# A change to a kernel

A Trainium2 kernel in raw Bass. Each change is traced through the code before it is run; then its result is given, and at the end why.

## The inputs

From the reference program:

~~~python
D_MODEL = 1024
BATCH = 1
SEQ = 256
DEPTH = 4
N_MIXERS = 3
N_SSD = (DEPTH + 2) // 3
N_SC = (DEPTH + 1) // 3
N_NA = DEPTH // 3
SSD_EXPAND = 2
SSD_D_INNER = SSD_EXPAND * D_MODEL
SSD_HEAD_DIM = 64
SSD_HEADS = SSD_D_INNER // SSD_HEAD_DIM
SSD_GROUPS = 8
SSD_STATE = 128
SSD_CONV = 5
SSD_CHUNK = 128
SSD_CONV_DIM = SSD_D_INNER + 2 * SSD_GROUPS * SSD_STATE
SSD_IN_DIM = SSD_D_INNER + SSD_CONV_DIM + 2 * SSD_HEADS
DT_MIN = 1e-3
DT_MAX = 1e-1
SC_CONV = 3
GRID_W = 64
NA_HEADS = 16
NA_HEAD_DIM = D_MODEL // NA_HEADS
NA_WIN_ROWS = 8
NA_WIN_COLS = 16
NA_QCOL_BLOCK = 16
NA_KEY_COLS = NA_QCOL_BLOCK + NA_WIN_COLS
FFN_DIM = 4 * D_MODEL
EPS = 1e-5
kernel_name = 'hybrid_ssd_shortconv_natten_encoder'
~~~

The reference program's inputs, by name, type and shape:

~~~text
x: float32 [1, 256, 1024]
ln_mix_g: float32 [4, 1024]
ln_mix_b: float32 [4, 1024]
ln_ffn_g: float32 [4, 1024]
ln_ffn_b: float32 [4, 1024]
ffn_w_in: float32 [4, 1024, 4096]
ffn_w_out: float32 [4, 4096, 1024]
ssd_w_in: float32 [2, 1024, 6208]
ssd_conv_w: float32 [2, 5, 4096]
ssd_conv_b: float32 [2, 4096]
ssd_dt_bias: float32 [2, 2, 32]
ssd_a_log: float32 [2, 2, 32]
ssd_d: float32 [2, 32]
ssd_norm_w: float32 [2, 2048]
ssd_w_out: float32 [2, 2048, 1024]
sc_w_in: float32 [1, 1024, 3072]
sc_conv_w: float32 [1, 3, 1024]
sc_w_out: float32 [1, 1024, 1024]
na_w_qkv: float32 [1, 1024, 3072]
na_rpb: float32 [1, 16, 15, 31]
na_w_out: float32 [1, 1024, 1024]
~~~

## The kernel

This version passes the check below. Parts that the changes do not touch are left out, as marked.

~~~python
from contextlib import ExitStack
import concourse.bass as bass
from concourse import mybir
F32 = mybir.dt.float32
F32R = mybir.dt.float32r
ALU = mybir.AluOpType
ACT = mybir.ActivationFunctionType
AX = mybir.AxisListType
P = 128
D = 1024
SEQ = 256
NT = SEQ // P
KT = D // P
DEPTH = 4
ALPHA = (2.0 * DEPTH) ** 0.25
EPS = 1e-5
FFN = 4 * D
DI = 2 * D
HD = 64
HEADS = DI // HD
G = 8
NST = 128
HPG = HEADS // G
TAPS = 5
CONV_DIM = DI + 2 * G * NST
CT = CONV_DIM // P
GW = DI // G
SC_TAPS = 3
GRID_W = 64
ROWS = SEQ // GRID_W
NAH = 16
NAD = D // NAH
WIN_R, WIN_C = 8, 16
RPB_R, RPB_C = 2 * WIN_R - 1, 2 * WIN_C - 1
BLOCK_HEADS = 4
UNIT = 2048
COLS = UNIT // KT
RAW = 3
SPLIT = 4
# ... lines 40 to 46 stand in the diff
LAYERS = [("ssd", 0), ("conv", 0), ("attn", 0), ("ssd", 1)]
def plan_units(layers):
    units, subs = [], []
    def add(names, kind, j, b):
        names[(kind, b)] = len(units)
        units.append((kind, j, b))
    for i, (kind, j) in enumerate(layers):
        names = {}
        if kind == "ssd":
            for g in range(G + 2):
                if g < G - 1:
                    add(names, "z", j, g)
                if g == 0:
                    add(names, "dt", j, 0)
                if g < G:
                    add(names, "bc", j, g)
                    add(names, "x", j, g)
                if g == G - 1:
                    add(names, "z", j, g)
                if g >= 2:
                    add(names, "so", j, g - 2)
        elif kind == "conv":
            for b in range(5):
                if b < 4:
                    for what in ("cc", "ch", "cb"):
                        add(names, what, j, b)
                if b >= 1:
                    add(names, "co", j, b - 1)
        else:
            for b in range(6):
                if b < 4:
                    for what in ("v", "q", "k"):
                        add(names, what, j, b)
                if b >= 2:
                    add(names, "no", j, b - 2)
        subs.append((kind, j, names))
        names = {}
        for b in range(FFN // COLS + MLP_LAG):
            if b < FFN // COLS:
                add(names, "fi", i, b)
            if b >= MLP_LAG:
                add(names, "fo", i, b - MLP_LAG)
        subs.append(("ffn", i, names))
# ... lines 90 to 93 left out
def build(nc, x, ln_mix_g, ln_mix_b, ln_ffn_g, ln_ffn_b, ffn_w_in, ffn_w_out, ssd_w_in, ssd_conv_w,
# ... lines 95 to 98 left out
    def weight_parts(u):
        kind, j, b = units[u]
        def cols(w, c0, n):
            return w[j].rearrange("(k p) n -> p k n", p=P)[:, :, c0:c0 + n]
        if kind == "dt":
            return [(cols(ssd_w_in, DI + CONV_DIM, 2 * HEADS), 0, 2 * HEADS)], KT, 2 * HEADS
        if kind == "bc":
            return [(cols(ssd_w_in, 2 * DI + b * NST, NST), 0, NST),
                    (cols(ssd_w_in, 2 * DI + (G + b) * NST, NST), NST, 2 * NST)], KT, COLS
        start = {"x": (ssd_w_in, DI), "z": (ssd_w_in, 0), "fi": (ffn_w_in, 0),
                 "cb": (sc_w_in, 0), "cc": (sc_w_in, D), "ch": (sc_w_in, 2 * D),
                 "q": (na_w_qkv, 0), "k": (na_w_qkv, D), "v": (na_w_qkv, 2 * D)}
        if kind in start:
            w, c0 = start[kind]
            return [(cols(w, c0 + b * COLS, COLS), 0, COLS)], KT, COLS
        w = {"so": ssd_w_out, "co": sc_w_out, "no": na_w_out, "fo": ffn_w_out}[kind]
        return [(w[j].rearrange("(k p) n -> p k n", p=P)[:, 2 * b:2 * b + 2, :], 0, D)], 2, D
    with ExitStack() as ctx:
# ... lines 117 to 123 left out
        xT = sb("xT", [P, KT, 2, SEQ], F32R)
# ... lines 125 to 129 left out
        sc_rows = E[0:KT, 1, 0:SC_TAPS * P].rearrange("c (q p) -> c q p", p=P)
# ... lines 131 to 134 left out
        conv = sb("conv", [P, 2, 2, SEQ])
# ... lines 136 to 144 left out
        sc_par = sb("sc_par", [P, SC_TAPS, KT])
        dt_bias = sb("dt_bias", [P, n_ssd, 2 * HEADS])
        a_neg = sb("a_neg", [P, n_ssd, 2 * HEADS])
        skip = sb("skip", [P, n_ssd, HEADS])
        dts = sb("dts", [P, NT, 2 * HEADS])
        dtt = xsT[:, :, :, :].rearrange("p a b c -> p (a b c)")[:, 0:6 * NT * 2 * HEADS].rearrange(
            "p (q t c) -> p q t c", q=6, t=NT)
        cs = sb("cumsum", [P, NT, 2 * HEADS])
        ncs = sb("neg_cumsum", [P, NT, 2 * HEADS])
        csT = sb("cumsum_rows", [2 * HEADS, SEQ])
# ... lines 155 to 159 left out
        rows_dram = nc.dram_tensor("cumsum_dram", [n_ssd, 2 * HEADS, SEQ], F32, kind="Internal").ap()
# ... lines 161 to 176 left out
        xt_high, xt_low = sem("xt_high"), sem("xt_low")
# ... lines 178 to 207 left out
        out_units = [u for u, (kind, _, _) in enumerate(units) if kind in ("so", "co", "no", "fo")]
        in_units = [u for u in range(len(units)) if u not in out_units]
        extra = [names[("fi", HEAD_UNITS - 1)] for kind, _, names in subs if kind == "ffn"]
        acc_of = {u: A[k % 2] for k, u in enumerate(u for u in in_units if u not in extra)}
        acc_of.update({u: Y[0][0] for u in extra})
        inner_of = {}
        last_unit = [max(names.values()) for _, _, names in subs]
        def ahead_of_norm(s, t):
            return last_unit[s] + AHEAD_OF_NORM[subs[s][0]][t]
        block = ctx.enter_context(nc.Block())
        def load_parameters(engine, j, landed):
# ... lines 219 to 224 left out
            engine.dma_start(dt_bias[:, j, :], ssd_dt_bias[j:j + 1].rearrange("a b c -> a (b c)")
                             .to_broadcast([P, 2 * HEADS])).then_inc(landed, 16)
            engine.dma_start(a_neg[:, j, :], ssd_a_log[j:j + 1].rearrange("a b c -> a (b c)")
                             .to_broadcast([P, 2 * HEADS])).then_inc(landed, 16)
            engine.dma_start(skip[:, j, :], ssd_d[j:j + 1].to_broadcast([P, HEADS])).then_inc(landed, 16)
# ... lines 230 to 252 left out
        def _(pool):
# ... lines 254 to 285 left out
            for s, (kind, j, names) in enumerate(subs):
                load_gain_bias(s)
                if kind == "ssd":
# ... lines 289 to 291 left out
                    def load_decays(g):
# ... lines 293 to 296 left out
                        for q, (off, width) in enumerate(E_PART):
                            back = q in (1, 2)
                            l0 = P if q == 3 else 0
                            r0 = (HEADS if back else 0) + g * HPG
                            src = rows[r0:r0 + HPG, l0:l0 + width]
                            src = bass.AP(src.tensor, src.offset, [[0, P], [SEQ, HPG], [1, width]])
                            pool.dma_start(slot[:, :, off:off + width], src).then_inc(e_landed[n % 2], 16)
                    def mask_decays(g):
# ... lines 305 to 307 left out
                        for q, (off, sign) in enumerate(((0, 1), (256, -1), (384 + P, -1), (640, 1))):
# ... lines 309 to 316 left out
                    def scale_xs(g):
# ... lines 318 to 321 left out
                        per_head = [[2 * HEADS, NT], [1, HPG], [0, HD]]
                        times_heads(xs_fwd, n, spread(dts[:, 0, g * HPG:(g + 1) * HPG], per_head))
                        c = HEADS + g * HPG
# ... lines 325 to 351 left out
                if kind == "attn":
                    def mask_bias(h):
                        pool.wait_ge(bias_landed[h % 4], 16 * ROWS * (h // 4 + 1))
                        edge = GRID_W - WIN_C
                        for half in range(2):
                            v = bias_b[h % 4][64 * half:64 * half + 64, :].rearrange("p (a c) -> p a c", c=GRID_W)
                            own(nc.gpsimd.affine_select(out=v[:, :, 0:edge], in_=v[:, :, 0:edge], compare_op=ALU.is_ge,
                                                        fill=GONE, base=WIN_C // 2 - GRID_W + 1,
                                                        pattern=[[0, 2 * ROWS], [1, edge]], channel_multiplier=1))
                            ins = nc.gpsimd.affine_select(out=v[:, :, WIN_C:], in_=v[:, :, WIN_C:], compare_op=ALU.is_ge,
                                                          fill=GONE, base=GRID_W - 1 + WIN_C // 2 - 1 - WIN_C,
                                                          pattern=[[0, 2 * ROWS], [-1, edge]], channel_multiplier=-1)
                        ins.then_inc(bias_masked, 1)
                    for h in range(NAH):
                        if h >= 4:
                            pool.wait_ge(s_biased, h - 3)
                        if h == 0:
                            pool.wait_ge(par_turned, n_ssd + 1)
                            if s:
                                pool.wait_ge(ln_out, 4 * s)
                        for r in range(ROWS):
                            src = bass.AP(na_rpb.tensor, na_rpb.offset + (h * RPB_R + WIN_R - 1 - r) * RPB_C
                                          + WIN_C - GRID_W, [[1, GRID_W], [RPB_C, ROWS], [1, GRID_W]])
                            c0 = (r // 2) * SEQ
                            dst = bias_b[h % 4][64 * (r % 2):64 * (r % 2) + 64, c0:c0 + SEQ]
                            pool.dma_start(dst.rearrange("p (a b) -> p a b", a=ROWS), src).then_inc(bias_landed[h % 4], 16)
                        if h >= 1:
                            mask_bias(h - 1)
                    mask_bias(NAH - 1)
                ln_power(s)
        @block.tensor
        def _(pe):
            acc_freed = []
            inn_freed = []
            n = dict.fromkeys(["conv", "z", "mlp", "op", "grp", "silu", "sc", "qkv", "head", "dt", "opu"], 0)
            def acc_bank(freed_by):
                k = len(acc_freed)
                if k >= 2:
                    pe.wait_ge(*acc_freed[k - 2])
                acc_freed.append(freed_by)
                return A[k % 2]
            def inner_bank(key, freed_by):
                k = len(inn_freed)
                inner_of[key] = I[k % 2]
                if k >= 2:
                    pe.wait_ge(*inn_freed[k - 2])
                inn_freed.append(freed_by)
                return I[k % 2]
            def weights(u):
# ... lines 401 to 421 stand in the diff
                                                  stop=(k == KT - 1 and part == 2))
                return mm
            def used(mm):
                mm.then_inc(w_used, 1)
            FORM = {"bc": features, "x": features, "z": tokens, "dt": tokens, "fi": features, "cb": features,
                    "cc": features, "ch": features, "q": features, "k": features, "v": tokens}
            def freed_by(kind):
                if kind in ("bc", "x"):
                    n["conv"] += 1
                    return pad_filled, n["conv"]
                if kind == "z":
                    n["z"] += 1
                    return silu_done, silu_count("z", n["z"] - 1)
                if kind == "dt":
                    n["dt"] += 1
                    return dt_biased, n["dt"]
                if kind == "fi":
                    n["mlp"] += 1
                    return relu_done, n["mlp"]
                if kind in ("q", "k", "v"):
                    n["qkv"] += 1
                    return qkv_done, n["qkv"]
# ... lines 444 to 459 stand in the diff
            def turn_x(s, t):
                for half in range(2):
                    if s:
                        pe.wait_ge(ln_out, 4 * (s - 1) + 2 * t + half + 1)
                    else:
                        pe.wait_ge(x_landed[t], 16)
                        pe.wait_ge(consts, 1)
                    bank = inner_bank(("xt", s, t, half), (xt_low, 4 * s + 2 * t + half + 1))
                    for q in range(4):
                        c = (4 * half + q) * P
                        mm = nc.tensor.transpose(bank[:, q * P:(q + 1) * P], xs[:, t, c:c + P], ident[:, :])
                    mm.then_inc(xt_turned, 1)
            def early_turn(s):
                return 0 < s < len(subs) and subs[s - 1][0] == "ffn"
            def head_units(s, us):
                banks = {}
                if s == 0:
                    turn_x(s, 0)
                for t in range(NT):
                    if s == 0 and t + 1 < NT:
# ... lines 480 to 489 stand in the diff
                pe.wait_ge(op_low, o + 1)
                for t in ts:
                    if first and s:
                        pe.wait_ge(y_free, 2 * (s - 1) + t + 1)
                    for k in ks:
                        for low, w in ((0, wh), (0, wl), (1, wh)):
                            for c in range(2):
                                mm = nc.tensor.matmul(Y[t][c][:, :], opT[:, o % ACTS, low, k, t * P:(t + 1) * P],
                                                      w[:, k * D + c * 512:k * D + (c + 1) * 512],
                                                      start=(first and k == 0 and low == 0 and w is wh),
                                                      stop=(last and k == 1 and low == 1))
                return mm
            def out_unit(s, u, first=False, between=None):
                o = n["opu"]
                n["opu"] += 1
                if between:
                    out_part(s, u, o, first, False, [0])
                    out_part(s, u, o, first, False, [1], [0])
                    between()
                    out_part(s, u, o, first, False, [1], [1]).then_inc(w_used, 1)
                else:
                    out_part(s, u, o, first, False, range(NT)).then_inc(w_used, 1)
            def tail(s, us, first=False):
                o = n["opu"]
                n["opu"] += len(us)
                for t in range(NT):
                    for i, u in enumerate(us):
                        mm = out_part(s, u, o + i, first and i == 0, i == len(us) - 1, [t])
                        if t == NT - 1:
                            mm.then_inc(w_used, 1)
                        if t == NT - 1 and early_turn(s + 1) and i == len(us) - 2:
                            turn_x(s + 1, 0)
                    if t == 0:
                        mm.then_inc(y_ready, 1)
            def turn_parameters():
                for n_dmas, landed in zip(n_par_dmas, par_landed):
                    pe.wait_ge(landed, 16 * n_dmas)
                pe.wait_ge(consts, 2)
                for j in range(n_ssd):
                    bank = inner_bank(("par", j), (par_done, 2 * (j + 1)))
                    for q in range(TAPS + 2):
                        rows = CT if q <= TAPS else DI // P
                        mm = nc.tensor.transpose(bank[:, q * CT:q * CT + rows], ssd_rows[0:rows, j, q, :], ident[0:rows, 0:rows])
                    mm.then_inc(par_turned, 1)
                bank = inner_bank(("par", n_ssd), (par_done, 2 * n_ssd + 1))
                for q in range(SC_TAPS):
                    mm = nc.tensor.transpose(bank[:, q * KT:(q + 1) * KT], sc_rows[:, q, :], ident[0:KT, 0:KT])
                mm.then_inc(par_turned, 1)
            for s, (kind, j, names) in enumerate(subs):
                if kind == "ffn":
                    last = FFN // COLS - 1
                    head_units(s, [names[("fi", b)] for b in range(HEAD_UNITS)])
                    for b in range(HEAD_UNITS, last + 1):
                        project(names[("fi", b)], range(NT))
                        for q in {HEAD_UNITS: range(HEAD_UNITS - 1), HEAD_UNITS + 1: [HEAD_UNITS - 1]}.get(b, []):
# ... lines 545 to 547 left out
                            for c in range(2):
                                for t in range(NT):
                                    mm = nc.tensor.transpose(bank[:, c * SEQ + t * P:c * SEQ + (t + 1) * P],
                                                             conv[:, o % 2, t, c * P:(c + 1) * P], ident[:, :])
# ... lines 552 to 557 left out
                elif kind == "ssd":
# ... lines 559 to 563 left out
                    def cumsum():
# ... lines 565 to 567 left out
                        H = HEADS
                        for t, c, terms in ((0, 0, ((prefix, 0),)), (0, H, ((suffix, 0), (ones, 1))),
                                            (1, 0, ((ones, 0), (prefix, 1))), (1, H, ((suffix, 1),))):
                            for i, (m, src) in enumerate(terms):
# ... lines 572 to 574 left out
                    def cumsum_rows():
                        pe.wait_ge(cs_copied, n0 // G + 1)
                        bank = inner_bank(("cs_rows", j), (cs_rows, n0 // G + 1))
                        for t in range(NT):
                            mm = nc.tensor.transpose(bank[0:2 * HEADS, t * P:(t + 1) * P], cs[:, t, :], ident[:, :])
# ... lines 580 to 598 left out
                    def scan(g):
# ... lines 600 to 603 left out
                        for h in range(HPG):
                            e = E[:, m % 2, h * E_HEAD:(h + 1) * E_HEAD]
                            c0, c1 = h * HD, GW + h * HD
                            for t, terms in ((0, ((0, xs_fwd, c0), (256, xs_bwd, c0), (384, xs_bwd, c1))),
                                             (1, ((P, xs_fwd, c0), (640, xs_fwd, c1), (384 + P, xs_bwd, c1)))):
                                for q, (c, v, cv) in enumerate(terms):
# ... lines 610 to 615 left out
                        bank = inner_bank(("op", o), (op_low, o + 1))
                        for c in range(2):
                            for t in range(NT):
                                mm = nc.tensor.transpose(bank[:, c * SEQ + t * P:c * SEQ + (t + 1) * P],
                                                         gate[:, t * GW + c * P:t * GW + (c + 1) * P], ident[:, :])
                        mm.then_inc(op_turned, 1)
                    project(names[("bc", 0)], range(NT))
                    cumsum()
                    cumsum_rows()
                    project(names[("x", 0)], range(NT))
                    for i in range(1, G - 1):
                        project(names[("z", i)], range(NT))
                        turn_xs(i - 1)
                        if i == 2:
                            project(names[("bc", i)], range(NT))
                        if i >= 2:
                            scan(i - 2)
                        state_products(i - 1)
                        if i != 2:
                            project(names[("bc", i)], range(NT))
                        if i > 2:
                            turn_gated(i - 2)
                        project(names[("x", i)], range(NT))
                        if i == 2:
                            turn_gated(i - 2)
                        if i >= 2:
                            out_unit(s, names[("so", i - 2)], first=(i == 2))
                    project(names[("bc", G - 1)], range(NT))
                    turn_xs(G - 2)
                    scan(G - 3)
                    state_products(G - 2)
                    project(names[("x", G - 1)], range(NT))
                    turn_gated(G - 3)
                    project(names[("z", G - 1)], range(NT))
                    scan(G - 2)
                    turn_xs(G - 1)
                    out_unit(s, names[("so", G - 3)], between=lambda: state_products(G - 1))
                    turn_gated(G - 2)
                    scan(G - 1)
                    out_unit(s, names[("so", G - 2)], between=lambda: turn_gated(G - 1))
                    tail(s, [names[("so", G - 1)]])
                    n["op"] += G
                elif kind == "conv":
# ... lines 659 to 665 stand in the diff
                            out_unit(s, names[("co", b - 1)], first=(b == 1))
                    tail(s, [names[("co", 2)], names[("co", 3)]])
                else:
                    head_units(s, [names[("v", 0)]])
                    def scores(h):
                        blk, hh = h // BLOCK_HEADS, h % BLOCK_HEADS
                        pe.wait_ge(qkv_done, 3 * blk + 3)
                        bank = inner_bank(("s", h), (s_biased, h + 1))
                        rows, c = slice(64 * (hh % 2), 64 * (hh % 2) + 64), (hh // 2) * SEQ
                        for t in range(NT):
                            mm = nc.tensor.matmul(bank[:, t * SEQ:(t + 1) * SEQ],
                                                  tri_a[rows, blk % 3, c + t * P:c + (t + 1) * P],
                                                  tri_b[rows, blk % 3, c:c + SEQ], start=True, stop=True)
                        mm.then_inc(s_ready, 1)
                    def turn_probs(h):
                        pe.wait_ge(p_done, h + 1)
                        bank = inner_bank(("pt", h), (pt_done, h + 1))
                        for k in range(NT):
                            for t in range(NT):
                                mm = nc.tensor.transpose(bank[:, k * SEQ + t * P:k * SEQ + (t + 1) * P],
                                                         prob_b[h % 2][:, t * SEQ + k * P:t * SEQ + (k + 1) * P], ident[:, :])
                        mm.then_inc(pt_ready, 1)
                    def mix_values(h):
                        blk, hh = h // BLOCK_HEADS, h % BLOCK_HEADS
                        pe.wait_ge(pt_done, h + 1)
                        bank = inner_bank(("o", h), (o_done, h + 1))
                        for t in range(NT):
                            for k in range(NT):
                                mm = nc.tensor.matmul(bank[:, t * NAD:(t + 1) * NAD],
                                                      probT_b[h % 2][:, k * SEQ + t * P:k * SEQ + (t + 1) * P],
                                                      tri_c[:, blk % 3, k * COLS + hh * NAD:k * COLS + (hh + 1) * NAD],
                                                      start=(k == 0), stop=(k == NT - 1))
                        mm.then_inc(o_ready, 1)
                    def turn_out(blk):
                        o = n["op"]
                        n["op"] += 1
                        pe.wait_ge(o_done, BLOCK_HEADS * (blk + 1))
                        bank = inner_bank(("op", o), (op_low, o + 1))
                        for c in range(2):
                            for t in range(NT):
                                mm = nc.tensor.transpose(bank[:, c * SEQ + t * P:c * SEQ + (t + 1) * P],
                                                         o_b[blk % 2][:, t * COLS + c * P:t * COLS + (c + 1) * P], ident[:, :])
                        mm.then_inc(op_turned, 1)
                    for b in range(6):
                        for k in range(4):
# ... lines 711 to 713 left out
                            if k < 3 and b < 4 and (b or k):
                                project(names[("vqk"[k], b)], range(NT))
# ... lines 716 to 718 left out
                                mix_values(h - 1)
                            if 0 <= h < NAH:
                                turn_probs(h)
                            if k == 1 and b >= 2:
                                turn_out(b - 2)
                    tail(s, [names[("no", 2)], names[("no", 3)]])
                if kind in ("ffn", "conv"):
                    n["op"] += FFN // COLS if kind == "ffn" else 4
        def reversed_rows(bank):
            ap = bank[:, :]
            return bass.AP(ap.tensor, ap.offset + GRID_W - 1, [list(ap.ap[0]), [GRID_W, 2 * ROWS], [-1, GRID_W]])
        def grid_rows(ap):
            return ap.rearrange("p a b -> p (a b)").rearrange("p (a c) -> p a c", c=GRID_W)
        def tap(j, q, ct):
            return ssd_par[:, j, q, ct:ct + 1]
        def channel_tiles(kind, g):
            return (2 * g, 2 * g + 1) if kind == "x" else (2 * G + g, 3 * G + g)
        @block.scalar
        def _(act):
            load_parameters(act, 0, par_landed[0])
            n = dict.fromkeys(["split", "step", "op", "turned", "grp", "conv", "th", "mlp"], 0)
            def split_to(last):
                while n["split"] <= min(last, len(units) - 1):
                    u = n["split"]
                    n["split"] += 1
                    _, k, c = weight_parts(u)
                    act.wait_ge(raw_landed[u % RAW], 32 * (u // RAW + 1))
                    if u >= SPLIT:
                        act.wait_ge(w_used, u - SPLIT + 1)
                    nc.scalar.activation(w_high[:, u % SPLIT, 0:k * c], raw[:, u % RAW, 0:k * c],
                                         ACT.Copy).then_inc(w_high_done, 1)
            def result(u):
                split_to(u + 3)
                act.wait_ge(w_used, u + 1)
                return acc_of[u]
            def operand(o):
                if o >= ACTS:
                    act.wait_ge(w_used, out_units[o - ACTS] + 1)
                return opT[:, o % ACTS, 0, :, :]
            def operand_high(o, ready, count):
                act.wait_ge(ready, count)
                nc.scalar.activation(operand(o), conv[:, o % 2, :, :], ACT.Copy).then_inc(op_high, 1)
            for s, (kind, j, names) in enumerate(subs):
                for t in range(NT):
                    if s:
                        split_to(ahead_of_norm(s - 1, t))
                        split_to(last_unit[s - 1] + 1)
                    for half in range(2):
                        act.wait_ge(xt_turned, 4 * s + 2 * t + half + 1)
                        bank = inner_of[("xt", s, t, half)]
                        nc.scalar.activation(xT[:, 4 * half:4 * half + 4, 0, t * P:(t + 1) * P],
                                             bank[:, :].rearrange("p (k c) -> p k c", k=4), ACT.Copy).then_inc(xt_high, 1)
                    if not s:
                        split_to(t)
                if kind == "ffn":
                    blocks = FFN // COLS
                    for b in range(blocks + 1):
                        if b < blocks:
                            o = n["op"] + b
                            bank = result(names[("fi", b)])
                            if o >= 2:
                                act.wait_ge(op_low, o - 1)
                            nc.scalar.activation(conv[:, o % 2, :, :], views(bank[:, :]), ACT.Relu).then_inc(relu_done, 1)
                        if b >= 1:
                            split_to(names[("fi", min(b + 1, blocks - 1))] + 2)
                            m = n["mlp"]
                            n["mlp"] += 1
                            o = n["op"] + b - 1
                            if b > HEAD_UNITS:
                                operand_high(o, square_done, m + 1)
                            else:
                                n["turned"] += 1
                                act.wait_ge(op_turned, n["turned"])
                                nc.scalar.activation(operand(o), views(inner_of[("op", o)][:, :]), ACT.Copy).then_inc(op_high, 1)
                    n["op"] += blocks
                elif kind == "ssd":
                    n0 = n["grp"]
                    n["grp"] += G
                    mixer = n0 // G
                    def start_conv(kind, g):
                        c = n["conv"]
                        n["conv"] += 1
                        bank = result(names[(kind, g)])
                        if c >= 2:
                            act.wait_ge(taps_done, 2 * (c - 1))
                        nc.scalar.activation(pad[:, c % 2, :, 2:2 + SEQ], views(bank[:, :]), ACT.Copy).then_inc(pad_filled, 1)
                        act.wait_ge(pad_filled, c + 1)
                        if c >= 2:
                            act.wait_ge(silu_done, silu_count("x" if c % 2 else "bc", (c - 2) // 2))
                        for q, ct in enumerate(channel_tiles(kind, g)):
                            nc.scalar.activation(conv[:, c % 2, q, :], pad[:, c % 2, q, 0:SEQ], ACT.Identity,
                                                 bias=tap(j, TAPS, ct), scale=tap(j, 0, ct)).then_inc(first_tap, 1)
                    def tanh_of(src, scale):
# ... lines 812 to 816 left out
                    def conv_tanh():
                        c = n["conv"] - 1
                        act.wait_ge(taps_done, 2 * (c + 1))
                        tanh_of(conv[:, c % 2, :, :].rearrange("p a b -> p (a b)"), 1.0)
                    def decays(g, heads):
                        m = n0 + g
                        act.wait_ge(e_masked, m + 1)
                        for h in heads:
                            for q, (off, width) in enumerate(E_PART):
                                col = (HEADS if q in (1, 2) else 0) + g * HPG + h
                                e = E[:, m % 2, h * E_HEAD + off:h * E_HEAD + off + width]
# ... lines 828 to 860 left out
                    if s == 0:
                        split_to(3)
# ... lines 863 to 872 left out
                    split_to(names[("dt", 0)] + 3)
# ... lines 874 to 878 left out
                    split_to(names[("bc", 0)] + 3)
                    act.wait_ge(cs_copied, mixer + 1)
                    nc.scalar.activation(ncs[:, :, :], inner_of[("cs", j)][:, 0:NT * 2 * HEADS]
# ... lines 882 to 889 left out
                    for i in range(1, G - 1):
                        z_tanh(i)
                        copy_xs(i - 1)
                        if i > 2:
                            squares(i - 2)
                            split_to(names[("bc", i)] + 3)
# ... lines 896 to 930 left out
                    split_to(names[("so", G - 1)] + 2)
# ... lines 932 to 935 left out
                elif kind == "conv":
                    for b in range(5):
                        if b < 4:
                            bank = result(names[("cc", b)])
# ... lines 940 to 942 left out
                        if b >= 1:
                            split_to(names[("cb", b - 1)] + 3)
                            operand_high(n["op"], sc_gated, b)
                            n["op"] += 1
                else:
# ... lines 948 to 955 left out
                    def scale_out(h):
# ... lines 957 to 961 left out
                        for t in range(NT):
                            c = t * COLS + hh * NAD
# ... lines 964 to 991 left out
            split_to(len(units) - 1)
        @block.vector
        def _(dve):
            n = dict.fromkeys(["split", "step", "op", "turned", "grp", "conv", "th", "mlp"], 0)
# ... lines 996 to 1004 left out
            def split_to(last):
                while n["split"] <= min(last, len(units) - 1):
                    u = n["split"]
                    n["split"] += 1
                    _, k, c = weight_parts(u)
                    dve.wait_ge(raw_landed[u % RAW], 32 * (u // RAW + 1))
                    dve.wait_ge(w_high_done, u + 1)
                    if u >= SPLIT:
                        dve.wait_ge(w_used, u - SPLIT + 1)
                    V.tensor_tensor(w_low[:, u % SPLIT, 0:k * c], raw[:, u % RAW, 0:k * c],
                                    f(w_high[:, u % SPLIT, 0:k * c]), ALU.subtract).then_inc(w_low_done, 1)
            def result(u):
                split_to(u + 3)
                dve.wait_ge(w_used, u + 1)
                return acc_of[u]
            def operand(o):
                if o >= ACTS:
                    dve.wait_ge(w_used, out_units[o - ACTS] + 1)
                return opT[:, o % ACTS, 1, :, :], f(opT[:, o % ACTS, 0, :, :])
            def operand_low(o, src):
                dve.wait_ge(op_high, o + 1)
                low, high = operand(o)
                V.tensor_tensor(low, src, high, ALU.subtract).then_inc(op_low, 1)
            def norm(s, t):
                split_to(ahead_of_norm(s, t))
                if t == 0:
                    dve.wait_ge(y_ready, s + 1)
                else:
                    dve.wait_ge(w_used, last_unit[s] + 1)
                halves = [xs[:, t, c * 512:(c + 1) * 512] for c in range(2)]
                a = step(V.scalar_tensor_tensor(out=halves[0], in0=halves[0], scalar=ALPHA, in1=Y[t][0][:, :],
                                                op0=ALU.mult, op1=ALU.add))
                V.scalar_tensor_tensor(out=halves[1], in0=halves[1], scalar=ALPHA, in1=Y[t][1][:, :],
                                       op0=ALU.mult, op1=ALU.add).then_inc(y_free, 1)
                after(a)
                V.bn_stats(stats[:, 0, :], halves[0])
                dve.wait_ge(y_free, 2 * s + t + 1)
                chain(V.bn_stats(stats[:, 1, :], halves[1]))
                chain(V.bn_aggr(mv[:, :], stats[:, :, :]))
                V.tensor_scalar(small[:, t:t + 1], mv[:, 1:2], EPS, None, ALU.add).then_inc(var_done, 1)
                dve.wait_ge(gb_landed, 32 * (s + 1))
                cents = []
                for c in range(2):
                    cents.append(step(V.scalar_tensor_tensor(out=halves[c], in0=halves[c], scalar=mv[:, 0:1],
                                                             in1=gb[:, 0, c * 512:(c + 1) * 512],
                                                             op0=ALU.subtract, op1=ALU.mult)))
                dve.wait_ge(rstd_done, 2 * s + t + 1)
                for c in range(2):
                    after(cents[c])
                    V.scalar_tensor_tensor(out=halves[c], in0=halves[c], scalar=small[:, 2 + t:3 + t],
                                           in1=gb[:, 1, c * 512:(c + 1) * 512],
                                           op0=ALU.mult, op1=ALU.add).then_inc(ln_out, 1)
            for s, (kind, j, names) in enumerate(subs):
                for t in range(NT):
                    if s:
                        norm(s - 1, t)
                        split_to(last_unit[s - 1] + 1)
                    for half in range(2):
                        m = 4 * s + 2 * t + half + 1
                        dve.wait_ge(xt_high, m)
                        dst = xT[:, 4 * half:4 * half + 4, :, t * P:(t + 1) * P]
                        V.tensor_tensor(dst[:, :, 1, :], inner_of[("xt", s, t, half)][:, :].rearrange("p (k c) -> p k c", k=4),
                                        f(dst[:, :, 0, :]), ALU.subtract).then_inc(xt_low, 1)
                    if not s:
                        split_to(t)
                if kind == "ffn":
                    def turned_low(o):
                        dve.wait_ge(op_turned, n["turned"] + 1)
                        n["turned"] += 1
                        operand_low(o, views(inner_of[("op", o)][:, :]))
                    for b in range(FFN // COLS):
                        o = n["op"]
                        n["op"] += 1
                        m = n["mlp"]
                        n["mlp"] += 1
                        result(names[("fi", b)])
                        dve.wait_ge(relu_done, m + 1)
                        V.tensor_tensor(conv[:, o % 2, :, :], conv[:, o % 2, :, :], conv[:, o % 2, :, :],
                                        ALU.mult).then_inc(square_done, 1)
                        if b + 1 < FFN // COLS:
                            split_to(names[("fi", b + 1)] + 2)
                        if 1 <= b <= HEAD_UNITS:
                            turned_low(o - 1)
                        if b >= HEAD_UNITS:
                            dve.wait_ge(square_done, m + 1)
                            operand_low(o, conv[:, o % 2, :, :])
                elif kind == "ssd":
                    n0 = n["grp"]
                    n["grp"] += G
                    mixer = n0 // G
                    def time_constants():
                        bank = result(names[("dt", 0)])
                        cols = 2 * HEADS
                        V.tensor_tensor(dtt[:, 0, :, :], bank[:, 0:NT * cols].rearrange("p (t c) -> p t c", t=NT),
                                        spread(dt_bias[:, j, :], [[0, NT], [1, cols]]), ALU.add).then_inc(dt_biased, 1)
                        dve.wait_ge(dt_exp, mixer + 1)
                        v, w1, e, r, r2, a = (dtt[:, q, :, :] for q in range(6))
                        chain(V.tensor_scalar(w1, e, 2.0, None, ALU.add))
                        chain(V.reciprocal(w1, w1))
                        chain(V.tensor_tensor(r, e, w1, ALU.mult))
                        chain(V.tensor_tensor(r2, r, r, ALU.mult))
                        chain(V.tensor_scalar(e, r2, 1.0 / 15, None, ALU.mult))
                        for q in (13, 11, 9, 7, 5, 3):
# ... lines 1108 to 1114 left out
                    def taps(kind, g):
                        c = n["conv"]
                        n["conv"] += 1
                        split_to(names[(kind, g)] + 3)
                        dve.wait_ge(first_tap, 2 * (c + 1))
                        done = [0, 0]
                        for q in range(1, TAPS):
                            for i, ct in enumerate(channel_tiles(kind, g)):
                                if q > 1:
                                    after(done[i])
                                y = conv[:, c % 2, i, :]
# ... lines 1126 to 1131 left out
                        return conv[:, c % 2, :, :].rearrange("p a b -> p (a b)")
# ... lines 1133 to 1147 left out
                    def decayed_products(g):
# ... lines 1149 to 1152 left out
                        for q, (off, width) in enumerate(E_PART):
                            l0 = (q // 2) * SEQ + (P if q == 3 else 0)
                            v = slot[:, :, off:off + width]
                            ins = V.tensor_tensor(v, v, spread(inner_of[("cb", m)][:, l0:l0 + width],
                                                               [[0, HPG], [1, width]]), ALU.mult)
# ... lines 1158 to 1169 left out
                    if s == 0:
                        split_to(3)
# ... lines 1172 to 1179 left out
                        V.tensor_copy(sc_par[:, :, :], inner_of[("par", n_ssd)][:, 0:SC_TAPS * KT]
                                      .rearrange("p (a b) -> p a b", b=KT)).then_inc(par_done, 1)
# ... lines 1182 to 1201 left out
                    split_to(names[("bc", 0)] + 3)
                    dve.wait_ge(cs_acc, mixer + 1)
                    V.tensor_copy(cs[:, :, :], inner_of[("cs", j)][:, 0:NT * 2 * HEADS]
                                  .rearrange("p (t c) -> p t c", t=NT)).then_inc(cs_copied, 1)
                    dve.wait_ge(cs_turned, mixer + 1)
                    V.tensor_copy(csT[:, :], inner_of[("cs_rows", j)][0:2 * HEADS, 0:SEQ]).then_inc(cs_rows, 1)
# ... lines 1208 to 1235 left out
                    split_to(names[("so", G - 1)] + 2)
# ... lines 1237 to 1240 left out
                elif kind == "conv":
                    for b in range(4):
# ... lines 1243 to 1253 left out
                        for q in range(SC_TAPS):
                            for i in range(2):
                                ct = 2 * b + i
                                y, src, w = conv[:, o % 2, i, :], pad[:, b % 2, i, 1 + q:1 + q + SEQ], sc_par[:, q, ct:ct + 1]
# ... lines 1258 to 1265 left out
                        V.tensor_tensor(conv[:, o % 2, :, :], conv[:, o % 2, :, :], views(bank[:, :]),
                                        ALU.mult).then_inc(sc_gated, 1)
                        dve.wait_ge(sc_gated, b + 1)
                        operand_low(o, conv[:, o % 2, :, :])
                else:
                    for b in range(6):
                        for k in range(4):
# ... lines 1273 to 1285 left out
                            if k < 3 and b < 4:
                                split_to(names[("vqk"[k], b)] + 3)
# ... lines 1288 to 1317 left out
~~~

## The check

Each version is built for the chip and then run in the instruction-level simulator with its race detector on. The run must end, and the outputs must be finite and agree with the reference within bounds. A version can fail by a data race, a semaphore race, a deadlock, NaN or inf, wrong values, a read of memory that it has not written, or a refusal by the build. The simulator fills memory that was never written with NaN and refuses most reads of bytes that still belong to an earlier tile.

## Change 1, to the kernel above

~~~diff
--- before.py
+++ after.py
@@ -40,7 +40,7 @@
 ACTS = 4
 HEAD_UNITS = 3
 MLP_LAG = 4
-AHEAD_OF_NORM = {"ffn": (0, 2), "ssd": (3, 3), "conv": (2, 3), "attn": (2, 3)}
+AHEAD_OF_NORM = {"ffn": (0, 1), "ssd": (3, 3), "conv": (2, 3), "attn": (2, 3)}
 E_HEAD = 768
 E_PART = [(0, 256), (256, 128), (384, 256), (640, 128)]
 GONE = -3.0e38
@@ -401,21 +401,28 @@
                 pe.wait_ge(w_high_done, u + 1)
                 pe.wait_ge(w_low_done, u + 1)
                 return w_high[:, u % SPLIT, :], w_low[:, u % SPLIT, :]
-            def features(u, bank, ts):
+            def x_half(s, t, half):
+                pe.wait_ge(xt_high, 4 * s + 2 * t + half + 1)
+                pe.wait_ge(xt_low, 4 * s + 2 * t + half + 1)
+            def features(u, bank, ts, arriving):
                 wh, wl = weights(u)
                 span = slice(ts[0] * P, (ts[-1] + 1) * P)
                 for c in range(2):
                     for k in range(KT):
+                        if arriving and c == 0 and k % (KT // 2) == 0:
+                            x_half(*arriving, k // (KT // 2))
                         col = k * COLS + c * P
                         for part, (w, low) in enumerate(((wh, 0), (wh, 1), (wl, 0))):
                             mm = nc.tensor.matmul(bank[:, c * SEQ:(c + 1) * SEQ][:, span], w[:, col:col + P],
                                                   xT[:, k, low, span], start=(k == 0 and part == 0),
                                                   stop=(k == KT - 1 and part == 2))
                 return mm
-            def tokens(u, bank, ts, width):
+            def tokens(u, bank, ts, arriving, width):
                 wh, wl = weights(u)
                 for t in ts:
                     for k in range(KT):
+                        if arriving and k % (KT // 2) == 0:
+                            x_half(*arriving, k // (KT // 2))
                         for part, (w, low) in enumerate(((wh, 0), (wh, 1), (wl, 0))):
                             mm = nc.tensor.matmul(bank[:, t * width:(t + 1) * width], xT[:, k, low, t * P:(t + 1) * P],
                                                   w[:, k * width:(k + 1) * width], start=(k == 0 and part == 0),
@@ -444,16 +451,16 @@
                 n["sc"] += 1
                 c = (n["sc"] - 1) // 3 + 1
                 return {"cc": sc_c, "ch": sc_prod, "cb": sc_gated}[kind], c
-            def project(u, ts, bank=None):
+            def project(u, ts, bank=None, arriving=None):
                 kind = units[u][0]
                 if bank is None:
                     freed = freed_by(kind)
                     bank = Y[0][0] if u in extra else acc_bank(freed)
                 form = tokens if kind == "fi" and units[u][2] < HEAD_UNITS else FORM[kind]
                 if form is features:
-                    mm = features(u, bank, ts)
+                    mm = features(u, bank, ts, arriving)
                 else:
-                    mm = tokens(u, bank, ts, 2 * HEADS if kind == "dt" else COLS)
+                    mm = tokens(u, bank, ts, arriving, 2 * HEADS if kind == "dt" else COLS)
                 if ts[-1] == NT - 1:
                     used(mm)
                 return bank
@@ -480,10 +487,8 @@
                         turn_x(s, t + 1)
                     if s and (t or not early_turn(s)):
                         turn_x(s, t)
-                    pe.wait_ge(xt_high, 4 * s + 2 * t + 2)
-                    pe.wait_ge(xt_low, 4 * s + 2 * t + 2)
-                    for u in us:
-                        banks[u] = project(u, [t], banks.get(u))
+                    for i, u in enumerate(us):
+                        banks[u] = project(u, [t], banks.get(u), arriving=(s, t) if i == 0 else None)
             def out_part(s, u, o, first, last, ts, ks=range(2)):
                 wh, wl = weights(u)
                 pe.wait_ge(op_high, o + 1)
@@ -659,7 +664,7 @@
                     head_units(s, [])
                     for b in range(5):
                         if b < 4:
-                            project(names[("cc", b)], range(NT))
+                            project(names[("cc", b)], range(NT), arriving=None if b else (s, NT - 1))
                             project(names[("ch", b)], range(NT))
                             project(names[("cb", b)], range(NT))
                         if 1 <= b < 3:
~~~

### Trace

**Step 1. Inventory.**
- Hunk 1: `AHEAD_OF_NORM["ffn"]` goes from (0, 2) to (0, 1). It sets how far `split_to` runs on scalar and vector before the norm that follows an ffn (w_high, w_low, w_high_done, w_low_done).
- Hunk 2: new `x_half`, waiting on xt_high and xt_low per half. `features` and `tokens` take `arriving` and call it at k = 0 and k = 4.
- Hunk 3: `project` passes `arriving` on.
- Hunk 4: `head_units` drops the two waits for both halves. The first unit of each t now carries them.
- Hunk 5: conv's `cc` block 0 gets arriving = (s, 1), since `head_units(s, [])` has no unit to carry the waits.

**Step 2. Numbers.** COLS = 256. Units per ssd: 8 z, 1 dt, 8 bc, 8 x, 8 so = 33. ffn: 16 + 16 = 32. conv: 12 + 4 = 16. attn: 16. Ranges:
- s0: 0-32
- s1: 33-64
- s2 (conv): 65-80
- s3: 81-112
- s4 (attn): 113-128
- s5: 129-160
- s6 (ssd): from 161, with z0 = 161, dt = 162, bc0 = 163, x0 = 164

**Step 3. Does a matmul read an xT half too early?** For `tokens` at t, k = 0 waits for 4s+2t+1 and k = 4 for 4s+2t+2. Half 0 fills k 0..3 and half 1 fills k 4..7, as `xT[:, 4 * half:4 * half + 4, ...]` says. High and low are both awaited. A second head unit has no wait of its own, but PE takes it after the first unit's k = 4 wait, so both halves are present. In `features` the waits stand at c == 0, and c == 1 follows them. Closed.

**Step 4. Conv at s = 2.** `cc` 0 spans both tokens tiles. Its waits are 4·2+2+1 = 11 at k = 0 and 12 at k = 4. Counts 9 and 10 (t = 0) lie below 11, and each counter's increments come from one engine in order, so t = 0 is covered too. With b > 0 `arriving` is None, after the wait for 12. Closed by `arriving=None if b else (s, NT - 1)`.

**Step 5. Do the removed waits protect an inner bank?** The turns at t = 1 take I[k % 2] through `inner_bank`, which waits on the xt_low count of the bank's user two turns back. Scalar's read precedes vector's, because vector waits xt_high before incrementing xt_low. The bank guard survives the removal.
Can scalar overwrite xT while PE still reads it? The writes wait for xt_turned from a transpose issued after the old matmuls. The Trainium skill's TensorE page says matmuls complete in program order. Closed.
The waits between k = 3 and k = 4 leave the accumulation group open, but nothing else is issued into that bank meanwhile.

**Step 6. Y[0][0] for the third head unit of an ffn.** Its t = 0 write follows a k = 4 wait in the first unit. That wait implies ln_out of t = 0, hence the norm has read Y[0]. Order kept.

**Step 7. Hunk 1 at s = 2.** `last_unit[1]` = 64. Scalar at t = 0 runs `split_to(64)`, then `split_to(65)`. At t = 1 it formerly ran `split_to(66)`, now 65 again, which does nothing. PE's head projects nothing, so it turns t = 1 without unit 66. Scalar and vector leave the loop, and scalar's `result(65)` splits to 68, which needs w_used >= 65 for unit 68, reached when unit 64 ended. No stall.

**Step 8. s = 4, attn.** `head_units(s, [names[("v", 0)]])` needs only unit 113 = last_unit[3] + 1, which both engines split before t = 0's copies. Unit 114 is projected after the head. No stall.

**Step 9. s = 6, ssd: which units stand in the head?** The call is in lines 559 to 563, left out. The printed code limits it. After the definitions PE begins with `project(names[("bc", 0)], range(NT))`, and the printed body never projects z 0 or dt, nor calls `turn_parameters`. Five hidden lines must hold n0 (used by `cumsum_rows`) and its counter, presumably the two lines that scalar and vector use, the conditional call of `turn_parameters`, and both projections. That leaves about one line, which fits a `head_units` with z0 and dt together. The start of s = 0 agrees: `if not s: split_to(t)` gives exactly units 0 and 1 inside the loop. The other table entries end in 3, the count of HEAD_UNITS that follow, and ffn's old final entry was 2. This is inference, not a printed line.

**Step 10. Trace of s = 6 with head [161, 162].** PE turned t = 0 in the tail (xt_turned 26). At t = 0 it skips the turn and projects 161 for [0]: w_high_done >= 162 and w_low_done >= 162. Then it reaches 162 for [0], where `weights(162)` waits w_high_done >= 163.
- Scalar: t = 0 does split_to(160) and split_to(161), and copies halves to xt_high 26. t = 1 has `split_to(160 + 1)`, a no-op, and again 161. Then `act.wait_ge(xt_turned, 27)`.
- Vector: norm(5, 1) does split_to(161) only, finishes ln_out, and waits xt_high >= 27.
- PE increments xt_turned to 27 only in `turn_x(6, 1)`, which `head_units` issues at t = 1, after unit 162 for [0].

So PE waits on scalar's split of 162, scalar on PE's turn, vector on scalar. With the old value 2, scalar split 162 before waiting for 27, and vector split it at the start of norm(5, 1). The unit's slot 162 % 4 needs w_used 159, long reached, so no other wait held it up.

**Step 11. Could ssd at s = 0 hang likewise?** There both turns precede the projections: `if s == 0 and t + 1 < NT` turns t = 1 first. Scalar thus gets past its waits and runs split_to(1). No hang, so the fault would appear only at the second ssd.

**Step 12. Weighing.** The per-half waits hold everywhere traced. The weak place is hunk 1: if the hidden ssd head holds z 0 and dt, the cycle at s = 6 is certain on every schedule. If dt is projected after the head, the version should pass. The line count, the s = 0 splits and the old 2 point to the former. Forecast: a deadlock at the start of the second ssd mixer.

Verdict before the run: it deadlocks (chance of passing: 12 in 100).

### Result

The version deadlocked.

~~~text
DeadlockException: Deadlock detected!
simulate(): machine quiescent with 9 timeline(s) still parked — deadlock:
  Core 0: ACT waits for PE, PE waits for ACT.
  Core 0: ACT is stuck at I-14291 (Activation, kernel.py:774): xt_turned (Sem128) is 26 and must be >= 27. PE I-9636 (Matmult, kernel.py:477) would add 1, but comes 29 instructions after I-9606, where PE is stuck; 5 more instructions would add to it.
  Core 0: PE is stuck at I-9606 (EventSemaphore, just before kernel.py:427): w_high_done (Sem116) is 162 and must be >= 163. ACT I-14296 (Activation, kernel.py:753) would add 1, but comes 3 instructions after I-14291, where ACT is stuck; 63 more instructions would add to it.
  Core 0: DVE is stuck at I-17060 (TensorTensor, kernel.py:1071): xt_high (Sem129) is 26 and must be >= 27. ACT I-14291 (Activation, kernel.py:774) would add 1, but ACT is stuck at it; 5 more instructions would add to it.
  Core 0: SP is stuck at I-709 (EventSemaphore, just before kernel.py:242): w_high_done (Sem116) is 162 and must be >= 163. ACT I-14296 (Activation, kernel.py:753) would add 1, but comes 3 instructions after I-14291, where ACT is stuck; 63 more instructions would add to it.
  Core 0: PL is stuck at I-1566 (EventSemaphore, just before kernel.py:303): rows_stored (Sem108) is 16 and must be >= 32. ACT I-14319 (DMACopy, kernel.py
~~~

## Trying a fix

Step 10 found this cycle. ACT's xt_turned 26 against 27 is its wait for the t = 1 turn; PE's w_high_done 162 against 163 is `weights(162)` ahead of `turn_x(6, 1)`. DVE and SP follow ACT. The repair must let both engines split unit 162 before that turn: the ffn entry needs 2 again.

~~~diff
--- before.py
+++ after.py
@@ -41,5 +41,5 @@
 HEAD_UNITS = 3
 MLP_LAG = 4
-AHEAD_OF_NORM = {"ffn": (0, 1), "ssd": (3, 3), "conv": (2, 3), "attn": (2, 3)}
+AHEAD_OF_NORM = {"ffn": (0, 2), "ssd": (3, 3), "conv": (2, 3), "attn": (2, 3)}
 E_HEAD = 768
 E_PART = [(0, 256), (256, 128), (384, 256), (640, 128)]
~~~

With (0, 2), scalar and vector split unit 162 before their t = 1 waits, so w_high_done and w_low_done reach 163 and PE can turn the tile. Slot 162 % 4 needs only w_used 159. The per-half waits stay; counts 4s+2t+1 and 4s+2t+2 cover every k. The remaining risk is a second fault hidden behind the stop, perhaps in an ssd head call that is left out. Chance of passing: 93 in 100.

The patched version passed the check.

The run confirms that the deadlock is gone, though not on a chip. The patch cures the fault by undoing hunk 1 and keeps the per-half waits. It gives up the shorter lead over the norm after an ffn. "The ffn entry needs 2 again" is too strong: any split of unit 162, on scalar and vector alike, ahead of their waits for the t = 1 turn would serve, provided that the split's own waits can be met at that place.

## Why change 1 failed

The rule comes from the code: a split that PE needs before an event must not be queued behind a wait for that event. Before the change, the ffn entry's final 2 kept this order on scalar and vector. The code's waits would hang a chip likewise; the Trainium skill's page on debugging hangs names unsatisfiable semaphore waits as a cause.

The trace in hindsight. The forecast of a deadlock was right, and by the real cause. Step 10 decided it and holds: its counts and its three waiting engines stand in the message, which also lists SP and PL as stuck.

Step 9 rested on left-out lines: that the ssd head holds both z 0 and dt was inferred from the line count, the splits at s = 0 and the old entry 2. The message settles that PE needs unit 162 before the t = 1 turn, and the patched version passes with the old entry. The message also agrees with step 11: s = 0 did not hang. The per-half waits traced in steps 3 to 6 stay in the patched version, which passed.

To carry over. When a change lowers how far one engine prepares work ahead, list every unit the consumer takes before it signals that engine's next wait, at each kind of sublayer boundary, and check that the last such unit is prepared before that wait on every engine that prepares it.
